# A change to a kernel

A Trainium2 kernel in raw Bass. Each change is traced through the code before it is run; then its result is given, and at the end why.

## The inputs

From the reference program:

~~~python
D_MODEL = 1024
BATCH = 1
SEQ = 512
DEPTH = 2
HEAD_DIM = 64
FOURIER_WIDTH = D_MODEL // 4
FOURIER_CH = HEAD_DIM
N_FOURIER_GROUPS = FOURIER_WIDTH // FOURIER_CH
ATTN_WIDTH = D_MODEL // 2
N_Q_HEADS = ATTN_WIDTH // HEAD_DIM
N_KV_HEADS = 2
KV_WIDTH = N_KV_HEADS * HEAD_DIM
MEM_WIDTH = D_MODEL // 4
N_MEM_HEADS = MEM_WIDTH // HEAD_DIM
N_MEM = 256
MIX_WIDTH = FOURIER_WIDTH + ATTN_WIDTH + MEM_WIDTH
IN_WIDTH = FOURIER_WIDTH + ATTN_WIDTH + 2 * KV_WIDTH + MEM_WIDTH
WINDOW = 128
BLOCK = 128
ROPE_THETA = 10000.0
D_FF = -(-8 * D_MODEL // (3 * 256)) * 256
EPS = 1e-6
NEG_INF = -1e30
D_FF_2 = 2816
NORM_EPS = 1e-6
LRU_WIDTH = 512
LRU_HEADS = 8
LRU_HEAD_DIM = LRU_WIDTH // LRU_HEADS
LRU_CONV_WIDTH = 4
LRU_C = 8.0
MLA_HEADS = 8
QK_NOPE_DIM = 64
QK_ROPE_DIM = 32
V_HEAD_DIM = 64
Q_LORA_RANK = 384
KV_LORA_RANK = 256
Q_BLOCK = 128
CONV_CH = 512
CONV_WIDTH = 31
N_BRANCH = 3
IN_A = 2 * LRU_WIDTH
IN_B = Q_LORA_RANK + KV_LORA_RANK + QK_ROPE_DIM
def setup_inputs(seed=0):
    out = dict(first_inputs(seed))
    for name, value in second_inputs(seed + 1).items():
        if name != "x":
            out[name + "_2"] = value
    return out
def setup_inputs(seed=0):
    import zlib
    import numpy as np
    out = dict(_drawn_inputs(seed))
    spreads = {}
    factors = {'sink': 8.0,
     'ffn1_norm_2': 8.0,
     'mix_norm_2': 4.463,
     'lru_conv_b_2': 2.886,
     'lru_b_gate_2': 25.369,
     'q_norm_2': 8.0,
     'kv_norm_2': 8.0,
     'conv_dw_b_2': 20.977,
     'conv_ln_g_2': 64.0,
     'conv_ln_b_2': 64.0,
     'conv_b_out_2': 47.665,
     'ffn2_norm_2': 8.0,
     'final_norm_2': 21.48,
     'b_in_2': 2.826}
    for name, (base, spread) in spreads.items():
        noise = np.random.default_rng([zlib.crc32(name.encode()), seed]).standard_normal(out[name].shape)
        drawn = base * np.exp(spread * noise) if base else spread * noise
        out[name] = __import__('jax').numpy.asarray(drawn.astype(out[name].dtype))
    for name, factor in factors.items():
        out[name] = (out[name] * factor).astype(out[name].dtype)
    return out
~~~

## The kernel

This version passes the check below. Parts that the changes do not touch are left out, as marked.

~~~python
from contextlib import ExitStack
import numpy as np
import concourse.bass as bass
from concourse import mybir
F32 = mybir.dt.float32
F32R = mybir.dt.float32r
I32 = mybir.dt.int32
ALU = mybir.AluOpType
ACT = mybir.ActivationFunctionType
P = 128
DEPTH = 2
SEQ = 512
D = 1024
DC = D // P
TC = SEQ // P
# ... lines 16 to 90 left out
    before = np.where(i[None, :] >= i[:, None], 0.0, MASKED)
# ... lines 92 to 119 left out
    def one(self, name, by=1):
        self.n[name] = self.n.get(name, 0) + by
        return by
# ... lines 123 to 127 left out
    def next(self, name, by=1):
        self.one(name, by)
        return self.now(name)
# ... lines 131 to 153 left out
SEVEN_ORDER = [(v - (name == "P3"), name) for v in range(N_SEVEN + 1)
               for name in ("P1", "P7", "P3", "P6", "P4", "P2", "P5")
               if (v < N_SEVEN or name == "P3") and (v or name != "P3")]
SEVEN_AT = {key: n + 1 for n, key in enumerate(SEVEN_ORDER)}
N_PRODUCTS = len(SEVEN_ORDER)
COPY_AT = {key: n + 1 for n, key in enumerate(key for key in SEVEN_ORDER if key[1] not in ("P4", "P2"))}
LAST_USE = ("P1", "P1", "P7", "P7", "P6", "P6", "P4", "P4", "P2", "P5", "P3")
# ... lines 161 to 167 left out
def two_blocks(nc, t, out):
# ... lines 169 to 230 left out
    X_SUMS = {"B11": 1, "T3": 3, "T2": 5, "B12": 6, "T4": 7, "B21": 8, "T1": 9, "B22": 10}
    X_FORMS = {"B11": (seven_x[:, 0, :], seven_x[:, 1, :]), "T3": (seven_x[:, 2, :], seven_x[:, 3, :]),
               "T2": (seven_x[:, 4, :], seven_x[:, 5, :]), "T4": (seven_x[:, 6, :], seven_x[:, 7, :]),
# ... lines 234 to 238 left out
    def w_form(name, v, slot):
        if name in ("A11", "A12", "S3", "S2"):
            at = ("A11", "A12", "S3", "S2").index(name) * QUAD
            return w_hi[:, slot, at:at + QUAD], w_lo[:, slot, at:at + QUAD]
        if v == 0:
            at = ("S1", "S4", "A22").index(name)
# ... lines 245 to 247 left out
    def w_sum(name, v, slot):
        if name in ("S3", "S2"):
            at = ("S3", "S2").index(name) * QUAD + 2 * QUAD
            return w_sums[:, slot, at:at + QUAD]
        at = ("S1", "S4").index(name)
# ... lines 253 to 257 left out
    def x_sum(name):
        return x_sums[:, X_SUMS[name], :]
# ... lines 260 to 323 left out
            for b in range(TC):
                first, end = max(b - 1, 0), min(b + 2, TC)
                rows = []
                for r in range(4):
                    half, chunk = (r // 2) * HEAD, 2 * kv + r % 2
                    rows.append((q[half:half + HEAD, chunk, b * P:(b + 1) * P],
                                 k[half:half + HEAD, kv, first * P:end * P]))
                vs = [[v[:, j, kv * HEAD:(kv + 1) * HEAD]] * 2 for j in range(first, end)]
                quads.append(dict(rows=rows, n=(end - first) * P, vs=vs, sink=4 * kv,
                                  mask=c1["window"][:, (first - b + 1) * P:(end - b + 1) * P],
                                  out=y_mix[:, 2 + 2 * kv:4 + 2 * kv, b * P:(b + 1) * P]))
        return quads
    def memory_quads(q, k, v):
        quads = []
        for pair in range(MEM_HEADS // 2):
            for c in range(2):
                rows = []
                for r in range(4):
                    half, b = (r // 2) * HEAD, 2 * c + r % 2
                    rows.append((q[half:half + HEAD, pair, b * P:(b + 1) * P], k[half:half + HEAD, pair, :]))
                vs = [[v[:, j, h * HEAD:(h + 1) * HEAD] for h in (2 * pair, 2 * pair + 1)] for j in range(MEM // P)]
                quads.append(dict(rows=rows, n=MEM, vs=vs, sink=None, mask=causal[:, 0:MEM],
                                  out=y_mix[:, 6 + pair, 2 * c * P:2 * (c + 1) * P].rearrange("p (t e) -> p t e", t=2)))
        return quads
    def mla_row(r):
        return slice(r * (r + 1) // 2 * P, (r + 1) * (r + 2) // 2 * P)
    stack = ExitStack()
    with stack:
        G = [stack.enter_context(nc.psum_tensor(f"products{i}", [P, 2, SEQ], F32)) for i in range(2)]
        B4, B5, B6, B7 = (stack.enter_context(nc.psum_tensor(f"small{i}", [P, SEQ], F32)) for i in range(4))
        sems = {}
        def sem(name):
            sems[name] = stack.enter_context(nc.semaphore(name))
            return sems[name]
        raw_loaded = [sem("raw_loaded0"), sem("raw_loaded1")]
        hi_ready = sem("hi_ready")
        lo_ready = sem("lo_ready")
        piece_done = sem("piece_done")
        read_out = [sem("read_out0"), sem("read_out1")]
        consts_loaded, x_loaded, rows_zeroed = sem("consts_loaded"), sem("x_loaded"), sem("rows_zeroed")
        rows_loaded, pos_loaded, turned = sem("rows_loaded"), sem("pos_loaded"), sem("turned")
        turn_copied, angle, table = sem("turn_copied"), sem("angle"), sem("table")
        soft_in, soft_exp, setup_done = sem("soft_in"), sem("soft_exp"), sem("setup_done")
        sin_done = sem("sin_done")
        x_ready = sem("x_ready")
        src_ready = sem("src_ready")
        ah_ready, al_ready = sem("ah_ready"), sem("al_ready")
        sq_ready, sq_used = sem("sq_ready"), sem("sq_used")
        totals_ready = sem("totals_ready")
        sum_ready = sem("sum_ready")
        pow_asked, pow_done = sem("pow_asked"), sem("pow_done")
        diag_ready = sem("diag_ready")
        root_asked, root_done = sem("root_asked"), sem("root_done")
# ... lines 377 to 382 stand in the diff
        y_copied = sem("y_copied")
        mem_loaded, c1_loaded, wf_zeroed, wf_loaded, dft_loaded = (
            sem(n) for n in ("mem_loaded", "c1_loaded", "wf_zeroed", "wf_loaded", "dft_loaded"))
        rot_ready, rot_used, rope_ready = sem("rot_ready"), sem("rot_used"), sem("rope_ready")
        swap_ready, swap_copied = sem("swap_ready"), sem("swap_copied")
        four_ready, four_copied = sem("four_ready"), sem("four_copied")
        s_ready, m_ready, e_ready, p_ready = (sem(n) for n in ("s_ready", "m_ready", "e_ready", "p_ready"))
        t_ready, pt_ready, o_ready, o_used = (sem(n) for n in ("t_ready", "pt_ready", "o_ready", "o_used"))
        fill_done, fill_read = sem("fill_done"), sem("fill_read")
        gate_zeroed, gate_loaded = sem("gate_zeroed"), sem("gate_loaded")
        branch_ready = sem("branch_ready")
        bias_done, xa_ready = sem("bias_done"), sem("xa_ready")
        gates_ready, sig_ready, e2_ready, v_ready = (sem(n) for n in ("gates_ready", "sig_ready", "e2_ready", "v_ready"))
        conv_done, mean_ready, centred, ln_ready = (sem(n) for n in ("conv_done", "mean_ready", "centred", "ln_ready"))
        gate_ready, merged_ready = sem("gate_ready"), sem("merged_ready")
        final_ready, tok_copied, stored = sem("final_ready"), sem("tok_copied"), sem("stored")
        Tally.carrier = sem("wait_carrier")
        row_loads = row_copies(t, rows, columns)
        n_setup_loads = 5
        block = stack.enter_context(nc.Block())
        def col(name, l, c, last=P):
            first, step = columns[name]
            return params[0:last, l * step + first + c:l * step + first + c + 1]
        row_order = (3, 2, 1, 0)
        score_banks = [B4[:], B5[:], B6[:], B7[:]]
        fill_bank, out_bank = G[0][:, 0, :], G[0][:, 1, :]
        window = window_quads(qT, kT, v_tok)
        quads = window + memory_quads(zmT, kmT, vm_tok)
        last_window = len(window)
        def turned_quad(n):
            return X[:, n % 2, :]
        def turn_bank(n):
            return G[1][:, n % 2, :]
        mix_squares = [tile[:, i, :] for tile, n in ((kT, 2), (qT, 4), (zmT, 2)) for i in range(n)]
        mix_order = sum(GROUPS, ())
        n_early = len(mix_order) - len(GROUPS[-1])
        mla_turned = [X[:, 2, :], X[:, 3, :]]
        mla_out = [G[0][:, 0, :], G[0][:, 1, :]]
        conv_squares = [glu[:, i, :] for i in range(LC)]
        lru_tanh, lru_square = (lru_tmp[:, 0, :], lru_tmp[:, 1, :]), (lru_tmp[:, 2, :], rs_b[:])
        rank_squares = [craw_sq[:, i, :] for i in range(5)]
        N_PAIRS = FC // 2
        SEVEN_TOTALS = {"seven_done": N_PRODUCTS, "part_copied": len(COPY_AT), "sums_ready": 2 * N_SEVEN,
                        "form_hi": 4 * N_SEVEN, "form_lo": 3 * N_SEVEN, "c11_ready": N_SEVEN, "c21_ready": N_SEVEN,
                        "c22_ready": N_SEVEN, "silu_ready": N_PAIRS, "h_ready": N_PAIRS}
        def z_bank(pair):
            return G[pair][:, 0, 0:HALF]
        def y_bank(pair):
            return G[pair][:, 1, 0:HALF]
        def w_bank(pair):
            return (B4, B5)[pair][:, 0:HALF]
        def gate_tiles(v):
            if v < 2:
# ... lines 436 to 523 left out
        def _(pe):
# ... lines 525 to 530 left out
            def piece(blocks, first=True, last=True, n=SEQ, fresh=None, hooks=None, signals=True, into=0, ends=False,
# ... lines 532 to 539 left out
                for b, k in order:
                    m, terms = blocks[b]
                    at, hi, lo = terms[k]
# ... lines 543 to 548 left out
                    for q, (w, x) in enumerate(((w_hi, hi), (w_hi, lo), (w_lo, hi))):
# ... lines 550 to 556 left out
            def tall(nk, width, hi, lo, k0=0, blocks=2, **how):
                piece([(P, [(k * width + b * P, hi[:, k0 + k, :], lo[:, k0 + k, :]) for k in range(nk)])
                       for b in range(blocks)], **how)
            def full(fresh=None, blocks=2, hi=a_hi, lo=a_lo, n=SEQ, hooks=None, **how):
                take_unit()
                tall(DC, blocks * P, hi, lo, blocks=blocks, fresh=fresh, n=n, hooks=hooks, **how)
            def sum_channels(n=SEQ):
                pe.wait_ge(sq_used, c.now("sq_used"))
                for i in range(n // P):
                    mm = pe.matmul(B7[:, i:i + 1], X[:, 1, i * P:(i + 1) * P], ones[:, 0:1], start=True, stop=True)
                mm.then_inc(sum_ready, 1)
            def sum_groups(totals, columns=B7[:]):
                pe.wait_ge(totals_ready, c.next("totals_ready"))
                for g, total in enumerate(totals):
                    for i in range(TC):
                        at = g * TC + i
                        mm = pe.matmul(columns[:, at:at + 1], total[:, i * P:(i + 1) * P], ones[:, 0:1], start=True, stop=True)
                mm.then_inc(sum_ready, 1)
            def spread_groups(totals, banks):
                for bank, total in zip(banks, totals):
                    pe.wait_ge(diag_ready, c.next("diag_ready"))
                    pe.matmul(bank, ones[:], total, start=True, stop=True).then_inc(sum_ready, 1)
            def spread(n=SEQ):
                pe.wait_ge(diag_ready, c.next("diag_ready"))
                pe.matmul(B7[:, 0:n], ones[:], X[:, 1, 0:n], start=True, stop=True).then_inc(sum_ready, 1)
            def seven():
                at = {name: c.now(name) for name in SEVEN_TOTALS}
                halves = c.now("half_lo")
                first_unit, first_group = c.unit, c.group
                for v, name in SEVEN_ORDER:
                    slot, pair = (first_unit + v) % 2, (first_group + v) % 2
                    if name == "P1":
                        w, x, out, starts = "A11", "B11", z_bank(pair), True
                        pe.wait_ge(form_lo, at["form_lo"] + 3 * v + 1)
                        if v < 2:
                            pe.wait_ge(read_out[pair], c.now(f"read_out{pair}") + 1)
                        else:
                            pe.wait_ge(part_copied, at["part_copied"] + COPY_AT[v - 2, "P3"])
                    elif name == "P7":
                        w, x, out, starts = "S3", "T3", y_bank(pair), True
                        pe.wait_ge(form_lo, at["form_lo"] + 3 * v + 2)
                        if v >= 2:
                            pe.wait_ge(c21_ready, at["c21_ready"] + v - 1)
                    elif name == "P6":
                        w, x, out, starts = "S2", "T2", z_bank(pair), False
                        pe.wait_ge(part_copied, at["part_copied"] + COPY_AT[v, "P1"])
                    elif name == "P4":
                        w, x, out, starts = "A22", "T4", y_bank(pair), False
                        pe.wait_ge(part_copied, at["part_copied"] + COPY_AT[v, "P7"])
                        pe.wait_ge(lo_ready, c.next("lo_ready"))
                        c.unit += 1
                    elif name == "P2":
                        w, x, out, starts = "A12", "B21", w_bank(pair), True
                        if v >= 2:
                            pe.wait_ge(c11_ready, at["c11_ready"] + v - 1)
                    elif name == "P5":
                        w, x, out, starts = "S1", "T1", z_bank(pair), False
                        pe.wait_ge(form_lo, at["form_lo"] + 3 * v + 3)
                        pe.wait_ge(part_copied, at["part_copied"] + COPY_AT[v, "P6"])
                    else:
# ... lines 617 to 623 stand in the diff
                        for q, (ww, xx) in enumerate(((wh, xh), (wh, xl), (wl, xh))):
                            mm = pe.matmul(out, ww[:, cut], xx[:, part], start=starts and k == 0 and q == 0,
                                           stop=name in ("P2", "P3", "P4") and k == 3 and q == 2, skip_group_check=True)
                    mm.then_inc(seven_done, 1)
                pe.wait_ge(part_copied, at["part_copied"] + COPY_AT[N_SEVEN - 2, "P3"])
# ... lines 629 to 635 stand in the diff
            def ffn(post_norm, early=False):
                full(fresh="al_ready")
                full(hooks=sums_beside(early))
                for _ in range(2 * N_PLAIN - 2):
                    full()
                seven()
                pairs = c.now("hl_ready")
                c.one("hl_ready", FC // 2)
                for _ in c.turns(pe, 0, 2, PER_TURN["ffn_out"], "ffn_out"):
                    for j in range(2):
                        for k0, nk in ((0, 8), (8, 8), (16, 6)):
                            take_unit()
                            tall(nk, 2 * P, h_hi, h_lo, k0=k0, first=k0 == 0, last=k0 == 16, pairs=pairs + k0 // 2)
                if post_norm:
                    c.one("sq_used", DC)
                    sum_channels()
                    spread()
            def latent_attention():
                for i in range(MLA_HEADS + 2):
                    if i < MLA_HEADS:
                        if i:
                            pe.wait_ge(m_ready, c.next("m_ready"))
                        for r in row_order:
                            n = (r + 1) * P
                            pe.matmul(score_banks[r][:, 0:n], q_head[0:QK, i, r * P:n], kv_head[0:QK, i, 0:n],
                                      start=True, stop=True).then_inc(s_ready, 1)
                    if i >= 2:
                        h = i - 2
                        out = mla_out[h // 2 % 2][h % 2 * HEAD:(h % 2 + 1) * HEAD, :]
                        def turn(kb):
                            for r in range(kb, TC):
                                at = mla_row(r).start + kb * P
                                mm = pe.transpose(turn_bank(kb)[:, (r - kb) * P:(r - kb + 1) * P],
                                                  mla_prob[h % 3][:, at:at + P], ident[:])
                            mm.then_inc(t_ready, 1)
                        def product(kb):
                            pe.wait_ge(pt_ready, c.next("pt_ready"))
                            if kb == 0 and h % 2 == 0 and h >= 4:
                                pe.wait_ge(o_used, c.next("o_used"))
                            mm = pe.matmul(out[:, kb * P:SEQ], v_head[:, kb, h * HEAD:(h + 1) * HEAD],
                                           mla_turned[kb % 2][:, 0:(TC - kb) * P], start=kb == 0, stop=kb == TC - 1)
                            if kb == TC - 1 and h % 2:
                                mm.then_inc(o_ready, 1)
                        pe.wait_ge(p_ready, c.next("p_ready"))
                        turn(0)
                        turn(1)
                        for kb in range(TC):
                            product(kb)
                            if kb + 2 < TC:
                                turn(kb + 2)
                c.one("m_ready")
                c.one("o_used", 2)
            def all_read_out():
                for p in range(2):
# ... lines 690 to 702 left out
            for l in range(DEPTH):
# ... lines 704 to 758 left out
                def fill_tile(hi, lo, b, part, parts=2, n=SEQ):
# ... lines 760 to 766 left out
                    for k in range(part * DC // parts, (part + 1) * DC // parts):
                        for q, (w, x) in enumerate(((w_hi, hi), (w_hi, lo), (w_lo, hi))):
# ... lines 769 to 881 left out
            for l in range(DEPTH):
# ... lines 883 to 953 left out
                def four(at, width, hi, lo):
                    return (P, [(at + k * width, hi[:, k, :], lo[:, k, :]) for k in range(LC)])
# ... lines 956 to 1003 left out
        def _(act):
# ... lines 1005 to 1054 left out
            def seven():
                at = {name: c.now(name) for name in SEVEN_TOTALS}
                halves = c.now("half_ready")
                c.one("half_ready", 4)
                def half_high(name):
                    act.activation(X_FORMS[name][0], x_sum(name), ACT.Copy).then_inc(half_hi, 1)
                def high_aa(v):
# ... lines 1062 to 1064 left out
                    if v >= 2:
                        act.wait_ge(seven_done, at["seven_done"] + SEVEN_AT[v - 2, "P2"])
# ... lines 1067 to 1072 left out
                def high_a22(v):
                    s = (c.split - 1) % 2
                    if v >= 2:
                        act.wait_ge(seven_done, at["seven_done"] + SEVEN_AT[v - 1, "P4"])
# ... lines 1077 to 1084 left out
                for i in range(N_PLAIN):
# ... lines 1086 to 1092 left out
                    if i == 0:
                        unit_done()
                        for n, name in enumerate(("B11", "T3", "T2", "T4")):
                            act.wait_ge(half_ready, halves + n + 1)
# ... lines 1097 to 1106 left out
                for v in range(N_SEVEN + 2):
# ... lines 1108 to 1112 left out
                    if 1 <= v <= N_SEVEN:
                        copied(v - 1, "P5", out_quarter(v - 1, 1, 1), z_bank(1 - pair))
                    if v < N_SEVEN - 1:
                        high_aa(v + 1)
                    elif last:
                        act.wait_ge(seven_done, at["seven_done"] + SEVEN_AT[v - 1, "P2"])
                        split_hi()
                    if v < N_SEVEN:
                        if v and v % 2 == 0:
                            act.wait_ge(h_ready, at["h_ready"] + max(N_PLAIN, v // 2))
                        copied(v, "P1", out_quarter(v, 0, 0), z_bank(pair))
                    if v == 0:
                        copied(v, "P7", p7_tile(v), y_bank(pair))
# ... lines 1126 to 1128 left out
                    if 0 < v < N_SEVEN:
                        if v >= 2:
                            act.wait_ge(c22_ready, at["c22_ready"] + v - 1)
                        copied(v, "P7", p7_tile(v), y_bank(pair))
                    if 1 <= v <= N_SEVEN:
                        copied(v - 1, "P3", out_quarter(v - 1, 0, 1), z_bank(1 - pair))
                        if v % 2:
                            for ready in (c11_ready, c21_ready, c22_ready):
                                act.wait_ge(ready, at[ready.name] + v)
                            act.wait_ge(part_copied, at["part_copied"] + COPY_AT[v - 1, "P3"])
                            act.activation(gate_tiles(v - 1), gate_tiles(v - 1), ACT.Silu).then_inc(silu_ready, 1)
                    if v < N_SEVEN:
                        copied(v, "P6", out_quarter(v, 1, 0), z_bank(pair))
# ... lines 1142 to 1144 left out
                    if v == N_SEVEN:
                        high_of_h(3)
                        act.wait_ge(seven_done, at["seven_done"] + SEVEN_AT[N_SEVEN - 1, "P2"])
# ... lines 1148 to 1447 left out
        def _(dve):
# ... lines 1449 to 1453 left out
            def split_lo():
# ... lines 1455 to 1458 left out
                dve.tensor_tensor(w_lo[:, s, :], raw[:, s, :], w_hi[:, s, :].bitcast(F32), ALU.subtract).then_inc(lo_ready, 1)
# ... lines 1460 to 1497 left out
            def lows_of_x(i, gain, l):
                dve.wait_ge(ah_ready, c.next("ah_ready"))
                dve.scalar_tensor_tensor(a_lo[:, i, :], xT[:, i, :], col(gain, l, i), a_hi[:, i, :].bitcast(F32),
                                         ALU.mult, ALU.subtract).then_inc(al_ready, c.one("al_ready"))
# ... lines 1502 to 1505 left out
            def low_of(dst, full, hi, signal):
                dve.wait_ge(ah_ready, c.next("ah_ready"))
                dve.tensor_tensor(dst, full, hi.bitcast(F32), ALU.subtract).then_inc(sems[signal], 1)
# ... lines 1509 to 1575 left out
            def seven(gain, l):
                at = {name: c.now(name) for name in SEVEN_TOTALS}
                def halves(first, slots, signals):
                    for k in range(4):
# ... lines 1580 to 1583 left out
                        if signals and k == 3:
                            made.then_inc(half_ready, c.one("half_ready"))
                        else:
                            stepped(made)
                def half_low(name):
                    dve.wait_ge(half_hi, c.next("half_hi"))
                    hi, lo = X_FORMS[name]
                    dve.tensor_tensor(lo, x_sum(name), hi.bitcast(F32), ALU.subtract).then_inc(half_lo, c.one("half_lo"))
                def first_sums(v):
# ... lines 1593 to 1595 left out
                    if v >= 2:
                        dve.wait_ge(seven_done, at["seven_done"] + SEVEN_AT[v - 2, "P6"])
                    s3, s2 = (quads_of(w_sum(name, v, s)) for name in ("S3", "S2"))
                    stepped(dve.tensor_tensor(s3, quarter(s, A11), quarter(s, A21), ALU.subtract))
                    settled()
                    dve.tensor_tensor(s2, quarter(s, A22), s3, ALU.subtract).then_inc(sums_ready, 1)
                def other_sums(v):
                    s = (c.split - 1) % 2
                    if v >= 2:
                        dve.wait_ge(seven_done, at["seven_done"] + SEVEN_AT[v - 2, "P3"])
                    s2, s4, s1 = (quads_of(w_sum(name, v, s)) for name in ("S2", "S4", "S1"))
                    dve.wait_ge(sums_ready, at["sums_ready"] + 2 * v + 1)
                    stepped(dve.tensor_tensor(s4, quarter(s, A12), s2, ALU.subtract))
                    dve.tensor_tensor(s1, quarter(s, A21), quarter(s, A22), ALU.add).then_inc(sums_ready, 1)
                def low_aa(v):
                    s = (c.split - 1) % 2
                    hi, lo = w_forms("AA", v, s)
                    whole = raw[:, s, :].rearrange("p (k b n) -> p k b n", b=2, n=P)[:, :, 0, :]
                    dve.wait_ge(form_hi, at["form_hi"] + 4 * v + 1)
                    if v >= 2:
                        dve.wait_ge(seven_done, at["seven_done"] + SEVEN_AT[v - 2, "P2"])
                    dve.tensor_tensor(quads_of(lo), whole, quads_of(hi).bitcast(F32), ALU.subtract).then_inc(form_lo, 1)
                def low_sums(name, v, n):
                    s = (c.split - 1) % 2
                    hi, lo = w_forms(name, v, s)
                    dve.wait_ge(form_hi, at["form_hi"] + 4 * v + n)
                    dve.wait_ge(sums_ready, at["sums_ready"] + 2 * v + 2)
                    settled()
                    dve.tensor_tensor(lo, w_pair_sum(name, v, s), hi.bitcast(F32), ALU.subtract).then_inc(form_lo, 1)
                def low_a22(v):
                    s = (c.split - 1) % 2
                    hi, lo = w_form("A22", v, s)
                    dve.wait_ge(form_hi, at["form_hi"] + 4 * v + 4)
                    if v >= 2:
                        dve.wait_ge(seven_done, at["seven_done"] + SEVEN_AT[v - 1, "P4"])
                    dve.tensor_tensor(quads_of(lo), quarter(s, A22), quads_of(hi).bitcast(F32), ALU.subtract).then_inc(lo_ready, 1)
                def with_p7(v):
                    dve.wait_ge(part_copied, at["part_copied"] + COPY_AT[v, "P5"])
                    out = out_quarter(v, 1, 1)
                    dve.tensor_tensor(out, out, p7_tile(v), ALU.add).then_inc(c22_ready, 1)
                def with_p4(v, pair):
                    dve.wait_ge(part_copied, at["part_copied"] + COPY_AT[v, "P6"])
                    dve.wait_ge(seven_done, at["seven_done"] + SEVEN_AT[v, "P4"])
                    out = out_quarter(v, 1, 0)
                    dve.tensor_tensor(out, out, y_bank(pair), ALU.add).then_inc(c21_ready, 1)
                def with_p2(v, pair):
                    dve.wait_ge(seven_done, at["seven_done"] + SEVEN_AT[v, "P2"])
                    out = out_quarter(v, 0, 0)
                    dve.tensor_tensor(out, out, w_bank(pair), ALU.add).then_inc(c11_ready, 1)
                def gated(v):
                    dve.wait_ge(silu_ready, at["silu_ready"] + N_PLAIN + v // 2 + 1)
                    dve.wait_ge(part_copied, at["part_copied"] + COPY_AT[v, "P3"])
                    for ready in (c11_ready, c21_ready, c22_ready):
                        dve.wait_ge(ready, at[ready.name] + v + 1)
                    dve.tensor_tensor(up_tiles(v), up_tiles(v), gate_tiles(v), ALU.mult).then_inc(h_ready, 1)
                def low_of_h(p):
                    dve.wait_ge(hh_ready, c.next("hh_ready"))
                    two = slice(2 * p, 2 * p + 2)
                    dve.tensor_tensor(h_lo[:, two, :], h_full[:, two, :], h_hi[:, two, :].bitcast(F32),
# ... lines 1655 to 1662 stand in the diff
                    if i == 0:
                        halves(0, (1, 6), True)
                        halves(4, (8, 10), False)
                    else:
                        first_sums(0)
                        other_sums(0)
                        low_aa(0)
                        low_sums("SS", 0, 2)
                        low_sums("S1S4", 0, 3)
                        low_a22(0)
                    piece()
                    p = group()
                    scaled(X[:, 2:4, :], p, rs)
                    dve.wait_ge(silu_ready, at["silu_ready"] + i + 1)
                    dve.wait_ge(read_out[p], c.now(f"read_out{p}"))
                    dve.tensor_tensor(h_full[:, 2 * i:2 * i + 2, :], X[:, 2:4, :], X[:, 0:2, :], ALU.mult).then_inc(h_ready, 1)
                    if i == 0:
                        split_lo()
                        settled()
                        dve.wait_ge(half_ready, c.now("half_ready"))
                        stepped(dve.tensor_tensor(x_sum("T1"), x_sum("B12"), x_sum("B11"), ALU.subtract))
                        dve.tensor_tensor(x_sum("T3"), x_sum("B22"), x_sum("B12"), ALU.subtract).then_inc(half_ready, c.one("half_ready"))
                        settled()
                        dve.tensor_tensor(x_sum("T2"), x_sum("B22"), x_sum("T1"), ALU.subtract).then_inc(
                            half_ready, c.one("half_ready"))
                        dve.wait_ge(half_ready, c.now("half_ready"))
                        dve.tensor_tensor(x_sum("T4"), x_sum("B21"), x_sum("T2"), ALU.subtract).then_inc(
                            half_ready, c.one("half_ready"))
                half_low("B21")
                half_low("T1")
                first = c.group
                for v in range(N_SEVEN):
                    pair = (first + v) % 2
                    last = v == N_SEVEN - 1
                    if last:
                        split_lo()
                    else:
                        first_sums(v + 1)
                    if v:
                        with_p7(v - 1)
                    if not last:
                        low_aa(v + 1)
                    if v == 0:
                        half_low("B22")
                    elif v % 2 == 0:
                        gated(v - 1)
                    if not last:
                        other_sums(v + 1)
                        low_sums("SS", v + 1, 2)
                    else:
                        low_of_h(0)
                    with_p4(v, pair)
                    if not last:
                        low_sums("S1S4", v + 1, 3)
# ... lines 1717 to 1880 left out
            for l in range(DEPTH):
# ... lines 1882 to 1891 left out
                for i in range(DC):
                    dve.wait_ge(ah_ready, c.next("ah_ready"))
                    dve.scalar_tensor_tensor(m_lo[:, i, :], memT[:, i, :], col("g_mem", l, i), m_hi[:, i, :].bitcast(F32),
                                             ALU.mult, ALU.subtract).then_inc(al_ready, c.one("al_ready"))
# ... lines 1896 to 1952 left out
                for i in range(len(quads) + 2):
                    if i < len(quads):
# ... lines 1955 to 1970 left out
                        else:
# ... lines 1972 to 1975 left out
                            negated = dve.tensor_tensor(stats[:, 2, four], stats[:, 3, four], below, ALU.subtract)
# ... lines 1977 to 2188 left out
                    settled()
                for j in range(0, DC // 2, 2):
                    for half in range(2):
                        piece()
                        dve.wait_ge(hl_ready, c.now("hl_ready"))
                        scaled(X[:, 2 * half:2 * half + 2, :], group(), rs)
                        split_lo()
                        if j == 0 and half == 0:
                            dve.wait_ge(sum_ready, c.next("sum_ready"))
                            dve.wait_ge(centred, c.now("centred"))
                            c.apart(dve)
                            for i in range(LC):
                                dve.tensor_tensor(conv[:, i, :], conv[:, i, :], B6[:], ALU.mult).then_inc(ln_ready, c.one("ln_ready"))
                            for i in range(LC):
                                low_of(yc_lo[:, i, :], conv[:, i, :], yc_hi[:, i, :], "branch_ready")
                    for half in range(2):
                        piece()
                        p = group()
                        gates, two = X[:, 2 * half:2 * half + 2, :], slice(2 * (j + half), 2 * (j + half) + 2)
                        dve.wait_ge(gate_ready, c.next("gate_ready"))
                        c.apart(dve)
                        for b in range(2):
                            done = dve.scalar_tensor_tensor(gates[:, b, :], G[p][:, b, :], col("conv_b_out", l, two.start + b),
                                                            gates[:, b, :], ALU.add, ALU.mult)
                        taken(done, p)
                        if half:
                            split_lo()
                        dve.wait_ge(read_out[p], c.now(f"read_out{p}"))
                        dve.tensor_tensor(gates, gates, partial[:, two, :], ALU.add).then_inc(
                            merged_ready, c.one("merged_ready"))
                        dve.wait_ge(merged_ready, c.now("merged_ready"))
                        low_of(mg_lo[:, two, :], gates, mg_hi[:, two, :], "hl_ready")
                        c.one("hl_ready")
                dve.wait_ge(hl_ready, c.now("hl_ready"))
                begin_sum()
                for j in range(4):
                    piece()
                    p = group()
                    x2 = xT[:, 2 * j:2 * j + 2, :]
                    taken(dve.tensor_tensor(x2, x2, G[p][:], ALU.add), p)
                    split_lo()
                    dve.wait_ge(read_out[p], c.now(f"read_out{p}"))
                    low_and_square((2 * j, 2 * j + 1), ("ffn2_norm", l))
                ffn("ffn2_norm", l, None, 0.5, early=True, next_gain=("ffn1_norm", l + 1) if l + 1 < DEPTH else None,
                    last=l + 1 == DEPTH)
            inverse_rms(rs, D)
            first = columns["final_norm"][0]
            for i in range(DC):
                dve.scalar_tensor_tensor(xT[:, i, :], xT[:, i, :], params[:, first + i:first + i + 1], rs[:],
                                         ALU.mult, ALU.mult).then_inc(final_ready, 1)
        @block.gpsimd
        def _(pool):
            c = Tally("gpsimd")
            def inverse_roots(*counts):
# ... lines 2243 to 2248 stand in the diff
            pool.wait_ge(x_loaded, 16)
            for l in range(DEPTH):
                pool.wait_ge(x_ready, c.next("x_ready", DC))
                c.apart(pool)
                pool.dma_start(mem_tok[:], t["mem"].rearrange("o (t p) d -> p (o t) d", p=P)).then_inc(mem_loaded, 16)
                inverse_roots(TC)
                for name, tile in c1.items():
                    at, n = CONSTS[name]
                    pool.dma_start(tile[:], t["consts"][:, at:at + n]).then_inc(c1_loaded, 16)
                pool.memset(wf[:], 0.0).then_inc(wf_zeroed, 1)
                pool.wait_ge(wf_zeroed, c.next("wf_zeroed"))
                c.apart(pool)
                for half in range(2):
                    pool.dma_start(wf[half * HEAD:(half + 1) * HEAD, :, half * HEAD:(half + 1) * HEAD],
                                   t["w_fourier"][bass.ds(l, 1), half::2].rearrange("o j c e -> c (o j) e")).then_inc(wf_loaded, 16)
                inverse_roots(MEM // P)
                pool.wait_ge(fill_done, c.next("fill_done", 4))
                c.apart(pool)
# ... lines 2267 to 2276 stand in the diff
                pool.wait_ge(gate_zeroed, c.next("gate_zeroed"))
                c.apart(pool)
                for half in range(2):
                    for i in range(2):
                        pool.dma_start(
                            gate_w[half * HEAD:(half + 1) * HEAD, :, i, half * HEAD:(half + 1) * HEAD],
                            t["lru_w_gate_2"][bass.ds(l, 1), half::2, :, i * HEAD:(i + 1) * HEAD].rearrange("o j c e -> c (o j) e"),
# ... lines 2284 to 2289 stand in the diff
def row_copies(t, rows, columns):
    whole = {"g_pre_mix": "g_pre_mix", "g_mem": "g_mem", "g_grp": "g_grp", "g_post_mix": "g_post_mix",
             "g_pre_ffn": "g_pre_ffn", "g_post_ffn": "g_post_ffn", "ffn1_norm": "ffn1_norm_2",
             "mix_norm": "mix_norm_2", "conv4_b": "lru_conv_b_2", "lambda": "lru_lambda_2", "q_norm": "q_norm_2",
             "kv_norm": "kv_norm_2", "dw_b": "conv_dw_b_2", "ln_g": "conv_ln_g_2", "ln_b": "conv_ln_b_2",
             "conv_b_out": "conv_b_out_2", "ffn2_norm": "ffn2_norm_2"}
    biases = {"b_a": 0, "b_b": IN_B, "b_c": IN_C, "b_g": IN_G}
    counts = dict(PARAM_ROWS, dw_w=CONV_TAPS * LC)
    out = []
    for name, n in counts.items():
        first, step = columns[name]
        if name != "dw_w":
            dst = rows[first % P:first % P + DEPTH * n, first // P, :]
        if name in whole:
            out.append((dst, t[whole[name]].rearrange("l (c p) -> (l c) p", p=P)))
            continue
        if name == "conv4_w":
            out.append((dst, t["lru_conv_w_2"].rearrange("l k (c p) -> (l k c) p", p=P)))
            continue
        if name == "final_norm":
            out.append((dst, t["final_norm_2"].rearrange("(c p) -> c p", p=P)))
            continue
        for l in range(DEPTH):
            at = first + l * step
            dst = rows[at % P:at % P + n, at // P, :]
            if name in biases:
                src = t["b_in_2"][l, biases[name]:biases[name] + n * P].rearrange("(c p) -> c p", p=P)
            elif name == "b_kpe":
                dst = dst[:, 0:QK]
                src = t["b_in_2"][l:l + 1, IN_C - QK:IN_C]
            elif name in ("b_r", "b_i"):
                half = HEAD * (name == "b_i")
                dst = dst.rearrange("c (t e) -> c t e", t=2)
                src = t["lru_b_gate_2"][l, :, half:half + HEAD].rearrange("(c t) e -> c t e", t=2)
            else:
                assert name == "dw_w"
                src = t["conv_dw_w_2"][l].rearrange("k (c p) -> (k c) p", p=P)
            out.append((dst, src))
    return out
_INS = ["x", "mem", "positions", "w_in", "w_fourier", "w_mem_kv", "w_out", "w_ffn_in", "w_ffn_out", "sink",
        "g_pre_mix", "g_mem", "g_grp", "g_post_mix", "g_pre_ffn", "g_post_ffn",
        "positions_2", "ffn1_norm_2", "ffn1_w1_2", "ffn1_w2_2", "mix_norm_2", "w_in_2", "b_in_2", "lru_conv_w_2",
        "lru_conv_b_2", "lru_w_gate_2", "lru_b_gate_2", "lru_lambda_2", "lru_w_out_2", "q_norm_2", "w_uq_2",
        "kv_norm_2", "w_ukv_2", "mla_w_o_2", "conv_dw_w_2", "conv_dw_b_2", "conv_ln_g_2", "conv_ln_b_2",
        "conv_w_out_2", "conv_b_out_2", "w_out_2", "ffn2_norm_2", "ffn2_w1_2", "ffn2_w2_2", "final_norm_2"]
def kernel(**inputs):
    import concourse.bacc as _bacc
    from concourse.bass_utils import run_bass_kernel_spmd as _run
    nc = _bacc.Bacc("TRN2", target_bir_lowering=False, num_devices=1)
    arrays, t = {}, {}
    for name in _INS:
        arrays[f"in_{name}"] = np.ascontiguousarray(inputs[name])
    arrays["in_consts"] = constants()
# ... lines 2343 to 2349 left out
~~~

## The check

Each version is built for the chip and then run in the instruction-level simulator with its race detector on. The run must end, and the outputs must be finite and agree with the reference within bounds. A version can fail by a data race, a semaphore race, a deadlock, NaN or inf, wrong values, a read of memory that it has not written, or a refusal by the build. The simulator fills memory that was never written with NaN and refuses most reads of bytes that still belong to an earlier tile.

## Change 1, to the kernel above

~~~diff
--- before.py
+++ after.py
@@ -377,6 +377,7 @@
         dve_step, act_step, pool_step = sem("dve_step"), sem("act_step"), sem("pool_step")
         silu_ready, h_ready, hh_ready, hl_ready = (sem(n) for n in ("silu_ready", "h_ready", "hh_ready", "hl_ready"))
         half_ready, half_hi, half_lo = sem("half_ready"), sem("half_hi"), sem("half_lo")
+        pool_lo = sem("pool_lo")
         seven_done, part_copied = sem("seven_done"), sem("part_copied")
         sums_ready, form_hi, form_lo = sem("sums_ready"), sem("form_hi"), sem("form_lo")
         c11_ready, c21_ready, c22_ready = sem("c11_ready"), sem("c21_ready"), sem("c22_ready")
@@ -617,7 +618,10 @@
                         w, x, out, starts = "S4", "B22", z_bank(pair), False
                         pe.wait_ge(part_copied, at["part_copied"] + COPY_AT[v, "P5"])
                     if v == 0:
-                        pe.wait_ge(half_lo, halves + ("P1", "P7", "P6", "P4", "P2", "P5", "P3").index(name) + 1)
+                        if name in ("P1", "P7", "P6", "P4"):
+                            pe.wait_ge(pool_lo, c.next("pool_lo"))
+                        else:
+                            pe.wait_ge(half_lo, halves + ("P2", "P5", "P3").index(name) + 1)
                     (wh, wl), (xh, xl) = w_form(w, v, slot), X_FORMS[x]
                     for k in range(4):
                         cut, part = slice(k * P, (k + 1) * P), slice(k * HALF, (k + 1) * HALF)
@@ -629,7 +633,7 @@
                 pe.wait_ge(c21_ready, at["c21_ready"] + N_SEVEN)
                 for name in SEVEN_TOTALS:
                     c.one(name, SEVEN_TOTALS[name])
-                c.one("half_lo", 7)
+                c.one("half_lo", 3)
             def sums_beside(early=False):
                 c.one("sq_used", DC)
                 return {(0, 0): sum_channels, (1, 0): spread} if early else {(0, 6): sum_channels, (1, 5): spread}
@@ -1655,8 +1659,7 @@
                                       ALU.subtract).then_inc(hl_ready, c.one("hl_ready"))
                 for i in range(N_PLAIN):
                     if i:
-                        for name in ("B11", "T3", "T2", "T4"):
-                            half_low(name)
+                        c.one("half_hi", 4)
                     if i:
                         piece()
                     scaled(X[:, 0:2, :], group(), rs)
@@ -2243,6 +2246,13 @@
                 for n in counts:
                     pool.wait_ge(pow_asked, c.next("pow_asked"))
                     pool.tensor_tensor(mean_sq[:, 0:n], mean_sq[:, 0:n], minus_half[:, 0:n], ALU.pow).then_inc(pow_done, 1)
+            def half_lows():
+                pool.wait_ge(half_ready, c.next("half_ready", 4))
+                for name in ("B11", "T3", "T2", "T4"):
+                    hi, lo = X_FORMS[name]
+                    pool.wait_ge(half_hi, c.next("half_hi"))
+                    pool.tensor_tensor(lo, x_sum(name), hi.bitcast(F32), ALU.subtract).then_inc(pool_lo, 1)
+                c.one("half_hi", 3)
             pool.memset(minus_half[:], -0.5).then_inc(pool_step, 1)
             pool.memset(mean_sq[:], 1.0).then_inc(pool_step, 1)
             pool.wait_ge(pool_step, 2)
@@ -2267,10 +2277,13 @@
                 pool.dma_start(dft[:], t["dft"].rearrange("(t p) i n -> p t i n", p=P)).then_inc(dft_loaded, 16)
                 c.one("fill_done", 4)
                 c.one("x_ready", DC)
-                inverse_roots(2 * TC, TC, TC, TC, TC)
+                inverse_roots(2 * TC, TC, TC, TC)
+                half_lows()
+                inverse_roots(TC)
             c.one("piece_done", 2 * 23)
             for l in range(DEPTH):
                 inverse_roots(TC)
+                half_lows()
                 pool.wait_ge(piece_done, c.next("piece_done", 16))
                 c.apart(pool)
                 pool.memset(gate_w[:], 0.0).then_inc(gate_zeroed, 1)
@@ -2284,6 +2297,7 @@
                         ).then_inc(gate_loaded, 16)
                 c.one("piece_done", 80 - 16)
                 inverse_roots(TC, 2 * TC, TC, TC)
+                half_lows()
             inverse_roots(TC)
     if Tally.wrong:
         raise ValueError(sorted({w[:3] for w in Tally.wrong}))
~~~

### Trace

1. The hunks, in order.
 - Hunk 1: new semaphore `pool_lo`.
 - Hunk 2: in PE `seven`, the v == 0 wait for P1, P7, P6, P4 becomes `pool_lo`. P2, P5, P3 keep `half_lo` with indices 1 to 3.
 - Hunk 3: the PE tally of `half_lo` goes from 7 to 3.
 - Hunk 4: DVE drops four `half_low` calls and tallies `half_hi` by 4.
 - Hunk 5: new Pool helper `half_lows`, which reads `x_sum(name)` and hi, writes lo, waits on `half_ready` and `half_hi`, and increments `pool_lo`.
 - Hunks 6 and 7: calls to it, one per first-model layer and two per second-model layer.

2. Semaphore supply. The printed declarations come to 93 with the carrier; one more gives 94. The Trainium skill's overview gives 256 per NeuronCore, so there is room.

3. Does DVE's `half_hi` count stay right? The old PE tally of 7 equals 4·(N_PLAIN−1)+3, so N_PLAIN is 2, and `c.one("half_hi", 4)` runs once, at i = 1. `half_low("B21")` then asks for base+5, T1 for +6, and B22 for +7. Act makes B11, T3, T2, T4 first, in its `enumerate` loop. The Act lines for the last three are partly left out, but DVE asks for the same values as before.

4. `half_lo` values. DVE now increments in the order B21, T1, B22: +1, +2, +3. PE reads B21 in P2 (+1), T1 in P5 (+2) and B22 in P3 (+3). The base moves by 3 per call: 0, 3, 6, up to 15 for the sixth. No printed line besides `seven` waits on `half_lo`; left-out Act lines cannot be judged.

5. `pool_lo` values. `SEVEN_ORDER` for v = 0 is P1, P7, P6, P4, P2, P5; P3 of v = 0 comes in the next turn, after P1 and P7 of v = 1. The order of `c.next("pool_lo")` is P1, P7, P6, P4, reading B11, T3, T2, T4. Pool loops over `("B11", "T3", "T2", "T4")`. The first call gives 1 to 4 on both sides, and the sixth gives 21 to 24. Each value meets its own operand.

6. Does PE still know that the hi forms are ready? Pool waits on `half_hi` before each subtraction, so `pool_lo` carries Act's write along. For v ≥ 1 the same x forms are read later in PE's order.

7. Are sum and lo one memory? `X_SUMS` has B11 at 1, T3 at 3, T2 at 5, T4 at 7, and the lo forms are `seven_x` slots 1, 3, 5, 7. The allocation is left out, but the numbers suggest that lo replaces its sum in place. The hazard to test is then Pool overwriting a sum that DVE still reads. DVE reads B11 for T1 and T1 for T2, and T2 for T4. `half_ready` rises once in `halves(0, (1, 6), True)`, then at T3, T2 and T4, so 4 per call. Pool begins with `pool.wait_ge(half_ready, c.next("half_ready", 4))`, met only when T4 has completed. T1 finished earlier, by `settled()` before T2. All DVE reads of slots 1 to 7 are over.

8. Act also reads those sums. Its read of sum n and its write of hi n are one activation, whose completion is the n-th `half_hi`. Pool's `c.next("half_hi")` takes +1 to +4 in the same order, then `c.one("half_hi", 3)` skips B21, T1, B22. Base 7 for the second call matches 7 per seven.

9. Does the single `half_ready` wait cover the later Pool subtractions? It stands before the first one. The PSUM page of the Trainium skill says the GpSimdE queue is strict FIFO. The caution about Q7 cores concerns an instruction reading partitions another core wrote; here operands keep their partitions and no subtraction reads another's output. Each subtraction's input comes from DVE or Act.

10. Write-after-read across calls. Does anything order Pool's lo writes after the previous seven's matmuls? DVE first rewrites the sums in `halves`. Its gates are in left-out lines, but if the slots are shared, DVE's sums already had to follow those reads. Also, a new ffn starts after `with_p4`-style waits on `seven_done` up to the last v. In reverse, DVE or Act rewriting slots after Pool's accesses is ordered through PE: P1 to P4 at v = 0 wait on `pool_lo` before raising `seven_done`.

11. What went with the removed DVE calls? They made DVE wait for Act's first four hi forms before `piece()` of i = 1. `half_low("B21")` waits for +5, which restores that knowledge before the v loop. Between the two, DVE writes X, `h_full`, w sums and w forms, with their own printed waits (`form_hi`, `read_out`, `silu_ready`). None of these names is an x slot that Act reads, though the v == 0 placement of S1, S4 and A22 is left out.

12. Pool position, first model. Roots per layer: TC, MEM // P, then 2·TC, TC, TC, TC, [half_lows], TC. The post-ffn request comes last because PE runs its `sum_channels` after the ffn output under `post_norm`. The fourth count is the pre-ffn norm: 2·TC and TC for groups, TC post-mix, TC pre-ffn. At i = 0 DVE uses `rs` in `scaled(...)` before it raises T3, T2, T4, so the pre-ffn power must be served before Pool blocks on `half_ready`. It is.

13. Second model. `inverse_roots(TC)` serves ffn1_norm, then half_lows, then the `piece_done` wait of 16. By PE, ffn1 has 4 plain pieces and 2·2·3 output pieces, 16 in all, so that wait is met only after this seven; half_lows ahead of it delays nothing that the seven needs. Next come TC (mix), 2·TC (ranks), TC (conv norm), TC (ffn2_norm), then half_lows. The next layer's request or the final norm comes after the seven. Six helper calls meet six sevens, and no circular wait appears.

14. Operands. All are SBUF by name (`seven_x`, `x_sums`), so the ban on GpSimd touching PSUM is respected. It is a subtraction with the same views DVE used, `hi.bitcast(F32)` and lo. The Trainium skill does not say whether a GpSimd output may be float32r; it names `tensor_tensor` as a GpSimd operation computed in fp32. The shared port with DVE only blocks, costing time. `X_FORMS` and `x_sum` are defined in an enclosing scope.

15. Weighing. No certain fault was found in count, order or placement. The riskiest new access is Pool's write of the T2 and B11 lo forms over sums that DVE reads for T4 and T1; the wait for four `half_ready` increments closes it. Left over are the float32r output on Pool and aliases in left-out lines. The forecast is a pass.

Verdict before the run: it passes the check (chance of passing: 84 in 100).

### Result

The version passed the check. It also gave the right result on a Trainium2 chip.

## Why change 1 passed

A near version failed with a semaphore race:

~~~text
SemaphoreRace: DVE (I-26631) increments semaphore 142:half_lo from 4 to 5 and is not ordered after PE (I-2650)'s wait for it >= 1, which can be met by Pool (I-33783) (incremented it to 1) and also by this update: on hardware the wait may pass after either.
~~~

From that version to this one:

~~~diff
--- before.py
+++ after.py
@@ -378,4 +378,5 @@
         silu_ready, h_ready, hh_ready, hl_ready = (sem(n) for n in ("silu_ready", "h_ready", "hh_ready", "hl_ready"))
         half_ready, half_hi, half_lo = sem("half_ready"), sem("half_hi"), sem("half_lo")
+        pool_lo = sem("pool_lo")
         seven_done, part_copied = sem("seven_done"), sem("part_copied")
         sums_ready, form_hi, form_lo = sem("sums_ready"), sem("form_hi"), sem("form_lo")
@@ -618,5 +619,8 @@
                         pe.wait_ge(part_copied, at["part_copied"] + COPY_AT[v, "P5"])
                     if v == 0:
-                        pe.wait_ge(half_lo, halves + ("P1", "P7", "P6", "P4", "P2", "P5", "P3").index(name) + 1)
+                        if name in ("P1", "P7", "P6", "P4"):
+                            pe.wait_ge(pool_lo, c.next("pool_lo"))
+                        else:
+                            pe.wait_ge(half_lo, halves + ("P2", "P5", "P3").index(name) + 1)
                     (wh, wl), (xh, xl) = w_form(w, v, slot), X_FORMS[x]
                     for k in range(4):
@@ -630,5 +634,5 @@
                 for name in SEVEN_TOTALS:
                     c.one(name, SEVEN_TOTALS[name])
-                c.one("half_lo", 7)
+                c.one("half_lo", 3)
             def sums_beside(early=False):
                 c.one("sq_used", DC)
@@ -1657,5 +1661,4 @@
                     if i:
                         c.one("half_hi", 4)
-                        c.one("half_lo", 4)
                     if i:
                         piece()
@@ -2249,5 +2252,5 @@
                     hi, lo = X_FORMS[name]
                     pool.wait_ge(half_hi, c.next("half_hi"))
-                    pool.tensor_tensor(lo, x_sum(name), hi.bitcast(F32), ALU.subtract).then_inc(half_lo, 1)
+                    pool.tensor_tensor(lo, x_sum(name), hi.bitcast(F32), ALU.subtract).then_inc(pool_lo, 1)
                 c.one("half_hi", 3)
             pool.memset(minus_half[:], -0.5).then_inc(pool_step, 1)
~~~

The easiest place to break was the count that tells PE which low forms exist. The change splits one signal between two engines: Pool makes the lows of B11, T3, T2 and T4, DVE those of B21, T1 and B22.

In the near version both engines raised `half_lo`. PE's wait for P1, `half_lo` >= 1, was meant for Pool's B11. The message names Pool (I-33783) as the increment that reached 1, and DVE (I-26631) as one that moved the count from 4 to 5 without being ordered after PE's wait (I-2650). DVE's `half_low("B21")` waits on `half_hi`, which Act raises. Nothing there waits for Pool's subtraction or for PE, so a DVE increment could meet a wait meant for B11's low. By the message, on hardware the wait may pass after either.

Here `.then_inc(pool_lo, 1)` is raised by Pool alone, in the order B11, T3, T2, T4. PE takes it in the order P1, P7, P6, P4, which reads those same operands. In the printed lines `half_lo` is raised only by DVE's `half_low`, three times a call, and PE waits with `("P2", "P5", "P3").index(name) + 1` and tallies 3. Each value then has one producer in one queue. The deciding rule, that a wait must not be one that either of two unordered increments from different engines can meet, comes from the message.

The trace in hindsight. The forecast was right. Steps 4 and 5 decided it: they match each `half_lo` and `pool_lo` value to its operand. They do not say that both engines raising one semaphore would have been a race, and step 15 ranks the in-place overwrite first instead. Recounted: 93 semaphores before and 94 after, six calls, `pool_lo` ending at 24, last `half_lo` base 15, 16 pieces in ffn1. Step 7's in-place layout, step 10's gates in `halves` and step 11's w slots at v == 0 rested on left-out lines or a guess. The pass settles, for the simulator, the doubt over a float32r output on Pool and the unseen aliases; the right result on the chip is separate evidence for that run.

To carry over. When part of a producer's work moves to another engine, check whether both engines would raise the same semaphore without an order between them. If so, matching totals are not enough for a wait that either engine's increment can meet, and each such wait value needs a producer that no other increment can stand in for.
